# A change to a kernel

A Trainium2 kernel in raw Bass. Each change is traced through the code before it is run; then its result is given, and at the end why.

## The inputs

From the reference program:

~~~python
D_MODEL = 1024
BATCH = 1
SEQ = 512
DEPTH = 1
EPS = 1e-6
NEG_INF = -1e30
DN_HEADS = 4
DN_DK = 128
DN_DV = 128
DN_KEY_W = DN_HEADS * DN_DK
DN_VAL_W = DN_HEADS * DN_DV
DN_CONV = 4
DN_CHUNK = 64
N_DIR = 2
DA_GROUPS = ((128, 1), (512, 4), (2048, 16))
DA_HEADS = 4
DA_HD = 128
DA_W = len(DA_GROUPS) * DA_HEADS * DA_HD
RP_BUCKETS = 32
RP_MAX_DIST = 1024
PEER_HEADS = 8
PEER_NKEYS = 128
PEER_QDIM = 256
PEER_TOPK = 16
PEER_EXPERTS = PEER_NKEYS * PEER_NKEYS
PEER_TOKEN_BLOCK = 128
IN_WIDTHS = (DN_KEY_W, DN_KEY_W, DN_VAL_W, DN_VAL_W, N_DIR * DN_HEADS, N_DIR * DN_HEADS,
             DA_W, DA_W, DA_W, D_MODEL, D_MODEL)
DEPTH_2 = 2
GRID_W = 64
CTX_LEN = 256
HEAD_DIM = 64
GLA_HEADS = 4
NA_HEADS = 6
SWA_HEADS = 6
SWA_KV_HEADS = 2
GLA_W = GLA_HEADS * HEAD_DIM
NA_W = NA_HEADS * HEAD_DIM
SWA_W = SWA_HEADS * HEAD_DIM
SWA_KV_W = SWA_KV_HEADS * HEAD_DIM
MIX_WIDTH = GLA_W + NA_W + SWA_W
GLA_RANK = 16
GLA_TAU = 16.0
GLA_CHUNK = 64
NA_KH = 8
NA_KW = 16
def setup_inputs(seed=0):
    out = dict(first_inputs(seed))
    for name, value in second_inputs(seed + 1).items():
        if name != "x":
            out[name + "_2"] = value
    return out
def setup_inputs(seed=0):
    import zlib
    import numpy as np
    out = dict(_drawn_inputs(seed))
    spreads = {}
    factors = {'dn_out_norm': 3.353,
     'rel_bias': 2.728,
     'norm_final': 2.684,
     'norm_mix_2': 3.917,
     'norm_ffn_2': 2.669,
     'gla_wa2_f_2': 2.932,
     'gla_wa2_b_2': 2.67,
     'gla_norm_2': 7.765,
     'na_rpb_2': 8.0,
     'swa_sink_2': 8.0}
    for name, (base, spread) in spreads.items():
        noise = np.random.default_rng([zlib.crc32(name.encode()), seed]).standard_normal(out[name].shape)
        drawn = base * np.exp(spread * noise) if base else spread * noise
        out[name] = jnp.asarray(drawn.astype(out[name].dtype))
    for name, factor in factors.items():
        out[name] = (out[name] * factor).astype(out[name].dtype)
    return out
~~~

## The kernel

This version passes the check below. Parts that the changes do not touch are left out, as marked.

~~~python
import math
from contextlib import ExitStack, contextmanager
import concourse.bass as bass
import numpy as np
from concourse import mybir
from concourse.alu_op_type import AluOpType as ALU
F32 = mybir.dt.float32
F32R = mybir.dt.float32r
U32 = mybir.dt.uint32
ACT = mybir.ActivationFunctionType
AX = mybir.AxisListType
P = 128
BANK = 512
D = 1024
T = 512
TC = 256
TT = T + TC
KD = D // P
TB = T // P
EPS = 1e-6
MASKED = -1e30
DN_HEADS, DN_CONV, N_DIR = 4, 4, 2
# ... lines 23 to 27 left out
GRID_W, HD = 64, 64
GLA_HEADS, GLA_RANK, GLA_TAU, GLA_CHUNK = 4, 16, 16.0, 64
# ... lines 30 to 52 left out
def stage(k, *names):
    with ExitStack() as cx:
        sems = [cx.enter_context(k.nc.semaphore(n)) for n in names]
        with k.nc.Block(no_gpsimd_drain=True) as block:
            yield (block, *sems)
        clear(k, sems)
@contextmanager
def buffers(k):
    with ExitStack() as cx:
        def sb(name, shape, dt=F32):
            k.uid += 1
            return cx.enter_context(k.nc.sbuf_tensor(f"{name}_{k.uid}", shape, dt))
        yield sb
class Chain:
    def __init__(self, eng, sem):
        self.eng, self.sem, self.n = eng, sem, 0
    def mark(self, ins):
        ins.then_inc(self.sem, 1)
        self.n += 1
        return ins
    def settle(self):
        self.eng.wait_ge(self.sem, self.n)
    def __call__(self, ins):
        self.mark(ins)
        self.settle()
# ... lines 78 to 83 left out
        def _(sp):
            for dst, src in pairs:
                sp.dma_start(dst, src).then_inc(loaded, 16)
            sp.wait_ge(loaded, 16 * len(pairs))
def chunks_of(n):
    return [(c, min(BANK, n - c)) for c in range(0, n, BANK)]
class Ring:
    SLOTS = 4
    def __init__(self, k, cx, sb, width):
        self.raw = sb("w_raw", [P, self.SLOTS, width])
# ... lines 94 to 106 left out
def gemm(k, name, ring, w, banks, plan, act=None, dve=None, extra=None, then=None):
    nc, ps = k.nc, k.ps
# ... lines 109 to 115 left out
    with stage(k, f"{name}_high", f"{name}_low", f"{name}_used", f"{name}_acted",
# ... lines 117 to 151 left out
        def _(eng):
# ... lines 153 to 155 left out
            def turn(i, first):
                for j in range(U):
                    n = splitting(eng, i, j, first)
                    nc.scalar.activation(ring.hi[:, j % 2, 0:n], ring.raw[:, j % Ring.SLOTS, 0:n],
                                         ACT.Copy).then_inc(high, 1)
# ... lines 161 to 166 left out
        def _(eng):
            def evict(tile, slot):
# ... lines 169 to 172 left out
                dve(tile, slot, slot * banks, eng, own).then_inc(evicted, 1)
            def turn(i, first):
                for j in range(U):
                    n = w[j % pieces].shape[2]
                    eng.wait_ge(high, i * U + j + 1)
# ... lines 178 to 211 left out
def split(k, name, x, out, tiles, n):
    nc = k.nc
    hi, lo = out
    with stage(k, f"{name}_high", f"{name}_low") as (block, high, low):
        @block.scalar
        def _(act):
            for t in range(tiles):
                nc.scalar.activation(hi[:, t, 0:n], x[:, t, 0:n], ACT.Copy).then_inc(high, 1)
        @block.vector
        def _(dve):
            for t in range(tiles):
                dve.wait_ge(high, t + 1)
                nc.vector.tensor_tensor(lo[:, t, 0:n], x[:, t, 0:n], hi[:, t, 0:n].bitcast(F32),
                                        ALU.subtract).then_inc(low, 1)
            dve.wait_ge(low, tiles)
def rmsnorm(k, name, x, tiles, n, out, ones, denom, scale, shift=None, groups=None, parts=None,
            root=None, again=False):
    nc, ps = k.nc, k.ps
    groups = groups or [list(range(tiles))]
    order = [t for g in groups for t in g]
    spans = chunks_of(n)
    jobs = [(g, c0, cn) for g in groups for c0, cn in spans]
    paired = all(len(g) % 2 == 0 for g in groups)
# ... lines 235 to 253 stand in the diff
                    for part, c0, cn in token_parts:
                        last = nc.scalar.activation(parts[0][:, t, c0:c0 + cn],
                                                    out[:, t, c0:c0 + cn], ACT.Identity,
                                                    bias=shift(t, part) if shift else 0.0)
                    last.then_inc(high, 1)
        if not again:
            @block.tensor
            def _(pe):
                for j, (g, c0, cn) in enumerate(jobs):
                    before = sum(len(h) for h in groups[:groups.index(g)])
                    if j >= 8:
                        pe.wait_ge(meaned, j - 7)
                    step = 2 if paired else 1
                    for i in range(0, len(g), step):
                        if paired:
                            pe.wait_ge(added, (before + i) // 2 + 1)
                        else:
                            pe.wait_ge(squared, before + i + 1)
# ... lines 272 to 280 stand in the diff
                        nc.gpsimd.tensor_tensor(parts[1][:, t, 0:n], out[:, t, 0:n],
                                                parts[0][:, t, 0:n].bitcast(F32), ALU.subtract)
        @block.vector
        def _(dve):
            if not again:
                if paired:
                    for i in range(0, len(order), 2):
                        a, b = (out[:, t, 0:n] for t in order[i:i + 2])
                        dve.wait_ge(squared, i + 2)
                        nc.vector.tensor_tensor(a, a, b, ALU.add).then_inc(added, 1)
# ... lines 291 to 302 stand in the diff
                    dve.wait_ge(high, j + 1)
                    for part, c0, cn in token_parts:
                        o, hi = out[:, t, c0:c0 + cn], parts[0][:, t, c0:c0 + cn].bitcast(F32)
                        if shift:
                            nc.vector.scalar_tensor_tensor(parts[1][:, t, c0:c0 + cn], o,
                                                           shift(t, part), hi, ALU.add, ALU.subtract)
                        else:
                            nc.vector.tensor_tensor(parts[1][:, t, c0:c0 + cn], o, hi, ALU.subtract)
            for j, t in enumerate(order):
                which = next(i for i, g in enumerate(groups) if t in g)
                for part, c0, cn in token_parts:
                    last = nc.vector.scalar_tensor_tensor(out[:, t, c0:c0 + cn], x[:, t, c0:c0 + cn],
                                                          scale(t, part), root[:, which, c0:c0 + cn],
                                                          ALU.mult, ALU.mult)
                last.then_inc(scaled, 1)
                if parts and j >= 2:
                    low(j - 2)
            if parts:
                for j in range(max(0, len(order) - 2), len(order)):
                    low(j)
def norm_split(k, name, x, n, scale, shift=None, parts=None, root=None, again=False):
    with buffers(k) as sb:
        room = sb("normed", [P, KD, n])
        rmsnorm(k, name, x, KD, n, room, k.ones, D, scale, shift, parts=parts, root=root,
                again=again)
def keep_warm(k, bank, n):
    for _ in range(n):
        k.nc.tensor.matmul(k.ps[:, bank, :], k.ones, k.square, start=True, stop=True)
def attention(k, name, units, dv, nseg, span):
    nc, ps = k.nc, k.ps
# ... lines 333 to 347 left out
    with buffers(k) as sb, stage(k, f"{name}_scored", f"{name}_biased", f"{name}_probs",
# ... lines 349 to 367 left out
        def _(pe):
            def turn_output(f):
                pe.wait_ge(normed, (f + 1) * per)
# ... lines 371 to 373 left out
            for u in range(n_units + LAG + 2):
# ... lines 375 to 384 left out
                if 0 <= u - LAG < n_units:
                    v = u - LAG
                    pe.wait_ge(probs, v + 1)
                    for g in range(begin[v], end[v]):
# ... lines 389 to 396 left out
                        last.then_inc(turned, 1)
                if 0 <= u - LAG - 1 < n_units:
# ... lines 399 to 401 left out
                    wait_from(pe, normed, v)
# ... lines 403 to 406 left out
                    last.then_inc(summed, 1)
                if u >= LAG + 2 and (u - LAG - 2) % per == per - 1:
                    turn_output((u - LAG - 2) // per)
        def keep(eng, g, copy):
            v, j0, n = shared[g]
            eng.wait_ge(turned, g + 1)
            wait_from(eng, summed, v - 1)
# ... lines 414 to 416 left out
        def _(act):
            for u in range(n_units + LAG + 2):
# ... lines 419 to 430 left out
                if u >= LAG + 2 and (u - LAG - 2) % per == per - 1:
# ... lines 432 to 437 left out
                    nc.scalar.activation(o, src, ACT.Copy).then_inc(odone, 1)
        @block.vector
        def _(dve):
            chain = Chain(dve, own)
            for u in range(n_units + LAG + 1):
                if u < n_units:
                    un = units[u]
                    dve.wait_ge(scored, u + 1)
                    wait_from(dve, turned, end[u - LAG - 1] if u > LAG else 0)
# ... lines 447 to 452 left out
                    for i, (at, bank, c0, _, _, bias) in enumerate(cols):
                        n = bias.shape[-1]
                        last = nc.vector.tensor_tensor_reduce(
                            out=s_sb[:, u % (LAG + 1), at:at + n],
                            in0=ps[:, (u % sets) * set_banks + bank, c0:c0 + n], in1=bias,
                            scale=1.0, scalar=-3e38, op0=ALU.add, op1=ALU.max,
# ... lines 459 to 466 left out
                if u > LAG:
                    v = u - LAG - 1
                    dve.wait_ge(summed, v + 1)
# ... lines 470 to 473 left out
                    nc.vector.tensor_scalar(o_sb[:, f % 2, c0:c0 + dv], ps[:, SUM, 0:dv],
                                            inv[:, v:v + 1], None, ALU.mult).then_inc(normed, 1)
def dilated_attention(k, io, x, scale, out):
    nc, ps = k.nc, k.ps
    H, G = DA_HEADS, len(DA_GROUPS)
    reach = [da_reach(g) for g in range(G)]
    spans = [(2 * r + 1) * P for r in reach]
    with buffers(k) as sb:
# ... lines 482 to 486 left out
        with buffers(k) as sb_x:
            xn = split_pair(sb_x, "xn", KD, T)
            norm_split(k, "norm_mix", x, T, scale, parts=xn, root=k.mix_root)
            with weight_ring(k) as ring:
                gemm(k, "da_q", ring, w_q, 1, [[(0, T, terms_of(xn, KD), True, True)]],
                     act=lambda t, s, b: nc.scalar.activation(q[:, t, :], ps[:, b, :], ACT.Copy,
                                                              scale=float(P) ** -0.5), then=w_k)
                gemm(k, "da_k", ring, w_k, 1, [[(0, T, terms_of(xn, KD), True, True)]],
                     act=lambda t, s, b: nc.scalar.activation(kk[:, t, :], ps[:, b, :], ACT.Copy))
            with buffers(k) as sb2, stage(k, "dv_w0", "dv_w1", "dv_bias", "dv_high", "dv_low",
                                          "dv_products", "dv_evicted") \
                    as (block, w0, w1, biased, high, low, products, evicted):
                PARTS, HK = 4, KD // 4
                raw = sb2("raw", [P, 2, HK * BANK])
# ... lines 501 to 504 left out
                def _(sp):
                    for u in range(PARTS * G):
                        wait_from(sp, low, u - 1)
                        g, part_no = divmod(u, PARTS)
                        sp.dma_start(raw[:, u % 2, :],
                                     io["w_dav"][g, :, part_no * HK * BANK:(part_no + 1) * HK * BANK])\
                            .then_inc(arrived[u % 2], 16)
                    sp.dma_start(bias[:, :], io["da_bias"]).then_inc(biased, 16)
                    sp.wait_ge(biased, 16)
                @block.tensor
                def _(pe):
                    for u in range(PARTS * G):
                        g, part_no = divmod(u, PARTS)
                        pe.wait_ge(low, u + 1)
                        for t in range(TB):
# ... lines 520 to 523 left out
                            tok = slice(t * P, (t + 1) * P)
# ... lines 525 to 535 left out
                def _(act):
                    for u in range(PARTS * G + 1):
                        if u < PARTS * G:
                            act.wait_ge(arrived[u % 2], 16 * (u // 2 + 1))
                            wait_from(act, products, (u - 1) * TB)
                            nc.scalar.activation(hi[:, u % 2, :], raw[:, u % 2, :], ACT.Copy)\
                                .then_inc(high, 1)
                        if u and u % PARTS == 0:
                            g = u // PARTS - 1
                            for t in range(TB):
                                j = g * TB + t
                                act.wait_ge(products, (g * PARTS + PARTS - 1) * TB + t + 1)
                                nc.scalar.activation(v[:, t, g * BANK:(g + 1) * BANK],
                                                     ps[:, j % 8, :], ACT.Copy).then_inc(evicted, 1)
                @block.vector
                def _(dve):
                    for u in range(PARTS * G):
                        dve.wait_ge(high, u + 1)
                        nc.vector.tensor_tensor(lo[:, u % 2, :], raw[:, u % 2, :],
                                                hi[:, u % 2, :].bitcast(F32), ALU.subtract)\
                            .then_inc(low, 1)
# ... lines 557 to 570 left out
def gated_delta(k, io, x, scale, out):
    nc, ps = k.nc, k.ps
    H, C = DN_HEADS, 3 * DN_HEADS
    LEFT = DN_CONV // 2
    PADDED = T + DN_CONV - 1
    with buffers(k) as sb:
        z = sb("dn_z", [P, H, T])
        mixed = sb("dn_qkv", [P, C, T])
# ... lines 579 to 582 left out
        cw = sb("dn_conv", [P, C, DN_CONV])
# ... lines 584 to 590 left out
        with buffers(k) as sb2:
            raw = sb2("dn_raw", [P, C, PADDED])
            with stage(k, "pad_done") as (block, padded):
                @block.gpsimd
                def _(pool):
                    nc.gpsimd.memset(raw[:, :, 0:LEFT], 0.0)
                    nc.gpsimd.memset(raw[:, :, LEFT + T:PADDED], 0.0).then_inc(padded, 1)
                    pool.wait_ge(padded, 1)
            w_qkv, w_z = [io["w_dn"][0:C, :, :]], [io["w_dn"][C:C + H, :, :]]
            with buffers(k) as sb3:
                xn = split_pair(sb3, "xn", KD, T)
# ... lines 602 to 609 left out
            with buffers(k) as sb3, stage(k, "dn_conv_done", "dn_silu", "dn_own_dve",
# ... lines 611 to 618 left out
                def _(pe):
                    pe.wait_ge(g_ready, 1)
                    g = gates["g"]
                    for d in range(N_DIR):
                        nc.tensor.matmul(ps[:, 1 + d, 0:TB * H], k.upto[d], g[:, :, d * H:(d + 1) * H],
                                         start=True, stop=True)
                    nc.tensor.matmul(ps[:, 3, 0:TB * N8], k.ones, g[:, :, :], start=True, stop=True)\
                        .then_inc(cum, 1)
                @block.vector
                def _(dve):
# ... lines 629 to 631 left out
                    chain(nc.vector.tensor_tensor(a[:, :, :], ab[:, :, 0:N8],
                                                  dt_bias.unsqueeze(1).broadcast_to([P, TB, N8]),
                                                  ALU.add))
                    nc.vector.tensor_scalar(tmp[:, 1, :, :], a[:, :, :], -1.0, None,
                                            ALU.mult).then_inc(own_dve, 1)
# ... lines 637 to 641 left out
                    chain(nc.vector.scalar_tensor_tensor(tmp[:, 3, :, :], a[:, :, :], 0.0,
                                                         tmp[:, 2, :, :], ALU.max, ALU.add))
                    chain(nc.vector.tensor_tensor(tmp[:, 3, :, :], tmp[:, 3, :, :],
                                                  rate[:, :].unsqueeze(1).broadcast_to([P, TB, N8]),
                                                  ALU.mult))
                    nc.vector.tensor_scalar(gates["g"][:, :, :], tmp[:, 3, :, :], -1.0, None,
                                            ALU.mult).then_inc(g_ready, 1)
                    dve.wait_ge(cum, 1)
                    for d in range(N_DIR):
                        nc.vector.tensor_copy(gates["gcum"][:, :, d * H:(d + 1) * H],
                                              ps[:, 1 + d, 0:TB * H].rearrange("p (t c) -> p t c", t=TB))
                    chain(nc.vector.tensor_copy(gates["decay_all"][:, :, :],
                                                ps[:, 3, 0:TB * N8].rearrange("p (t c) -> p t c", t=TB)))
                    nc.vector.tensor_tensor(tmp[:, 0, :, :], gates["decay_all"][:, :, :],
                                            gates["gcum"][:, :, :], ALU.subtract).then_inc(pre, 1)
# ... lines 657 to 672 stand in the diff
                    nc.scalar.activation(rate[:, :], a_log, ACT.Exp)
                    act.wait_ge(pre, 1)
                    chain(nc.scalar.activation(tmp[:, 0, :, :], tmp[:, 0, :, :], ACT.Exp))
                    nc.scalar.activation(tmp[:, 2, :, :], tmp[:, 0, :, :], ACT.Ln, bias=1.0)\
                        .then_inc(soft, 1)
                    ab = ab_sb
                    nc.scalar.activation(gates["beta"][:, :, :], ab[:, :, N8:2 * N8], ACT.Sigmoid)
                    act.wait_ge(pre, 2)
                    nc.scalar.activation(tmp[:, 1, :, :], gates["gcum"][:, :, :], ACT.Exp)
                    nc.scalar.activation(gates["decay_to_end"][:, :, :], tmp[:, 0, :, :], ACT.Exp)
                    nc.scalar.activation(gates["decay_all"][:, :, :], gates["decay_all"][:, :, :],
                                         ACT.Exp).then_inc(exped, 1)
# ... lines 685 to 702 stand in the diff
                    nc.scalar.activation(dst.rearrange("p a b -> p (a b)"), ps[:, j, :], ACT.Copy)\
                        .then_inc(kept, 1)
            @block.tensor
            def _(pe):
                for c in range(2 * H):
                    pe.wait_ge(squared, c + 1)
                    nc.tensor.matmul(ps[:, c, :], k.ones, sq[:, c, :], start=True, stop=True)\
                        .then_inc(summed, 1)
                pe.wait_ge(normed, 1)
                for j in range(2 * TB):
                    for h in range(H):
                        c = (1 if j < TB else 2) * H + h
                        last = nc.tensor.transpose(ps[:, j, h * P:(h + 1) * P],
                                                   mixed[:, c, (j % TB) * P:(j % TB + 1) * P], k.ident)
# ... lines 717 to 730 stand in the diff
                last.then_inc(normed, 1)
        with buffers(k) as sb2:
            B = N_DIR * TB
            intra = sb2("dn_intra", [P, B, H, P])
            q_dec = sb2("dn_qdec", [P, B, H, P])
            u_all = sb2("dn_u", [P, B, H, P])
            w_all = sb2("dn_w", [P, B, H, P])
            delta_solve(k, mixed, k_tok, v_tok, gates, intra, q_dec, u_all, w_all)
            delta_scan(k, gates, k_tok, intra, q_dec, u_all, w_all, out)
        normed_out = mixed
        one_col = out_norm
        rmsnorm(k, "dn_norm", out, H, T, normed_out[:, 0:H, :], k.ones, P, lambda t, part: one_col,
                groups=[[h] for h in range(H)])
        with stage(k, "dn_gated") as (block, gated):
            @block.vector
            def _(dve):
                nc.vector.tensor_tensor(out[:, :, :], normed_out[:, 0:H, :], z[:, :, :], ALU.mult)\
                    .then_inc(gated, 1)
                dve.wait_ge(gated, 1)
def raw_gates(k, xn, w_ab, out):
    nc, ps = k.nc, k.ps
# ... lines 752 to 775 stand in the diff
    nc, ps = k.nc, k.ps
    H = DN_HEADS
    LEVELS = P.bit_length() - 1
    batches = [(d, t) for t in range(TB) for d in range(N_DIR)]
    G = 4
    with buffers(k) as sb:
# ... lines 782 to 786 left out
        y = mixed[:, 2 * H:3 * H, :].rearrange("p i (h e) -> p i h e", h=H)
        def flat(a):
            return a.rearrange("p a b -> p (a b)")
        def per_head(col):
            return col.unsqueeze(2).broadcast_to([P, H, P])
        def per_tile(m):
            return m.unsqueeze(1).broadcast_to([P, H, P])
        for g0 in range(0, len(batches), G):
# ... lines 795 to 797 left out
            with stage(k, "ds_pre", "ds_diff", "ds_dec", "ds_own", "ds_strict", "ds_pool", "ds_c",
                       "ds_y", "ds_ykept", "ds_z", "ds_x", "ds_uw", "ds_end") as \
                    (block, pre, diffed, decayed, own, strict_ready, pooled, c_ready, y_ready,
                     y_kept, z_ready, x_ready, uw_ready, ended):
                @block.tensor
                def _(pe):
                    for i, (d, t) in group:
                        wait_from(pe, strict_ready, i - 1)
                        tok = slice(t * P, (t + 1) * P)
# ... lines 807 to 855 left out
                def _(pool):
                    for i, (d, t) in group:
                        rows = slice(d * H, (d + 1) * H)
# ... lines 859 to 929 left out
def delta_scan(k, gates, k_tok, intra, q_dec, u_all, w_all, out):
    nc, ps = k.nc, k.ps
    H = DN_HEADS
    with buffers(k) as sb, stage(k, "sc_w", "sc_v", "sc_out", "sc_state", "sc_kept", "sc_s",
# ... lines 934 to 966 left out
        def _(pool):
            for i, (n, d, t) in enumerate(steps[:N_DIR * (TB - 1)]):
                wait_from(pool, s_done, i - 1)
                nc.gpsimd.tensor_tensor(
                    k_dec[:, d, :, :], k_tok[:, t, :, :],
                    gates["decay_to_end"][:, t, d * H:(d + 1) * H].unsqueeze(2)
                    .broadcast_to([P, H, P]), ALU.mult).then_inc(kdec_ready, 1)
        @block.vector
        def _(dve):
            for i, (n, d, t) in enumerate(steps):
# ... lines 977 to 988 left out
                if other < i:
                    dve.wait_ge(out_kept, other + 1)
                    nc.vector.tensor_tensor(o, o, got, ALU.add).then_inc(out_kept, 1)
# ... lines 992 to 1006 left out
def merge_branches(k, io, x, scale, o_dn, o_da):
    nc, ps = k.nc, k.ps
    H = DN_HEADS
    with buffers(k) as sb:
        merged = split_pair(sb, "merged", KD, T)
        with weight_ring(k) as ring, buffers(k) as sb2:
            xn = split_pair(sb2, "xn", KD, T)
            dn, da = split_pair(sb2, "o_dn", H, T), split_pair(sb2, "o_da", H, T)
            norm_split(k, "norm_merge", x, T, scale, parts=xn, root=k.mix_root,
                       again=True)
# ... lines 1017 to 1023 left out
            def dve(tile, s, b, eng, own):
                V = nc.vector
                V.tensor_tensor(part[:, s, 0, :], sig[:, s, 0, :], ps[:, b + 2, :], ALU.mult)
                V.tensor_tensor(part[:, s, 1, :], sig[:, s, 1, :], ps[:, b + 3, :], ALU.mult)\
                    .then_inc(own, 1)
                eng.wait_ge(own, tile * 3 + 1)
                V.tensor_tensor(part[:, s, 0, :], part[:, s, 0, :], part[:, s, 1, :], ALU.add)\
                    .then_inc(own, 1)
                eng.wait_ge(own, tile * 3 + 2)
                V.tensor_copy(merged[0][:, tile, :], part[:, s, 0, :]).then_inc(own, 1)
                eng.wait_ge(own, tile * 3 + 3)
# ... lines 1035 to 1044 left out
class Modulation:
# ... lines 1046 to 1049 left out
        self.k, self.w, self.silu_c, self.b_mod, self.mods = k, io["w_mod"], silu_c, b_mod, mods
    names = ("mod_in0", "mod_in1", "mod_in2", "mod_in3", "mod_used", "mod_kept",
             "mod_turned", "mod_done")
    def rooms(self, sb, sems):
        self.arrived, (self.used, self.kept, self.turned, self.done) = sems[:4], sems[4:]
        self.ring = sb("mod_ring", [P, self.UNITS, KD // self.UNITS * BANK])
        self.rows = sb("mod_rows", [P, 2, BANK])
# ... lines 1057 to 1065 left out
    def multiply(self, pe, c0, n):
        nc, ps = self.k.nc, self.k.ps
        def turn_rows(c, b):
            pe.wait_ge(self.kept, c + 1)
# ... lines 1070 to 1073 left out
            last.then_inc(self.turned, 1)
        def turn(i, first):
            for b in range(2):
                c = c0 + i * 2 + b
                if not (first and b < 2):
                    pe.wait_ge(self.kept, c - 1)
# ... lines 1080 to 1098 left out
    def keep(self, act, c0, n):
        for c in range(c0, c0 + n):
            act.wait_ge(self.used, (c + 1) * self.UNITS)
            wait_from(act, self.turned, c - 1)
            self.k.nc.scalar.activation(self.rows[0:2, c % 2, :], self.k.ps[0:2, self.SUM[c % 2], :],
                                        ACT.Copy).then_inc(self.kept, 1)
    def finish(self, dve):
        dve.wait_ge(self.turned, self.CHUNKS)
        n = self.CHUNKS * BANK // P
        self.k.nc.vector.tensor_tensor(
            self.mods[:, :, :],
            self.k.ps[:, self.TURNED, 0:2 * n].rearrange("p (t c) -> p t c", c=2),
            self.b_mod[:, :].unsqueeze(2).broadcast_to([P, n, 2]), ALU.add).then_inc(self.done, 1)
        dve.wait_ge(self.done, 1)
def experts(k, io, x, xn, modulation):
    nc, ps = k.nc, k.ps
# ... lines 1115 to 1149 left out
                def _(sp):
                    modulation.fetch(sp)
# ... lines 1152 to 1269 left out
    nc, ps = k.nc, k.ps
# ... lines 1271 to 1310 left out
        def _(pe):
            def turn(b, g0, i, first):
                for j in range(BANKS):
                    g = g0 + i * BANKS + j
                    if not first:
                        pe.wait_ge(kept, g - BANKS + 1)
                    pe.wait_ge(hot_ready, g + 1)
                    for m in range(SUB):
                        last = nc.tensor.matmul(ps[:, j, m * P:(m + 1) * P], hot2[:, j % HOTS, m, :],
                                                hot1[:, j % HOTS, m, :], start=True, stop=True)
                    last.then_inc(built, 1)
            turns(pe, turn)
        @block.scalar
        def _(act):
            def turn(b, g0, i, first):
                for j in range(BANKS):
                    act.wait_ge(built, g0 + i * BANKS + j + 1)
                    nc.scalar.activation(
                        room[b % 2][:, :, bass.ds((i * BANKS + j) * SUB, SUB)],
                        ps[:, j, :].rearrange("p (m i) -> p i m", m=SUB), ACT.Copy).then_inc(kept, 1)
            def each_block(b):
                if b >= 2:
                    act.wait_ge(stored[b % 2], 16 * STORES * (b // 2))
            turns(act, turn, each_block)
        @block.sync
        def _(sp):
            n = P // STORES
            for b in range(TB):
                sp.wait_ge(kept, (b + 1) * per_block)
                for s in range(STORES):
                    sp.dma_start(gates[s * n:(s + 1) * n, :, b * BLOCK:(b + 1) * BLOCK]
                                 .rearrange("i p t -> p i t"),
                                 room[b % 2][:, s * n:(s + 1) * n, :]).then_inc(stored[b % 2], 16)
            for b in range(2):
                sp.wait_ge(stored[b], 16 * STORES * (TB // 2))
def expert_products(k, io, x, xn):
    nc, ps = k.nc, k.ps
    GROUP, SLOTS = KD, 4
    groups = P // GROUP
    with buffers(k) as sb, stage(k, *[f"ex_w{s}" for s in range(SLOTS)],
# ... lines 1351 to 1354 left out
        high, low, used, gelued, weighted, added, own = sems[2 * SLOTS:]
        raw = sb("ex_raw", [P, SLOTS, KD * P])
# ... lines 1357 to 1471 left out
    nc, ps = k.nc, k.ps
# ... lines 1473 to 1475 left out
        def _(pe):
            for j, (dst, srcs) in enumerate(jobs):
                wait_from(pe, kept_a if j % 2 == 0 else kept_d, (j - 8) // 2 + 1 if j >= 8 else 0)
                for i, src in enumerate(srcs):
                    last = nc.tensor.transpose(ps[:, j % 8, i * P:(i + 1) * P], src, k.ident)
                last.then_inc(turned, 1)
        @block.scalar
        def _(act):
            for j, (dst, srcs) in enumerate(jobs):
                if j % 2 == 0:
                    act.wait_ge(turned, j + 1)
                    nc.scalar.activation(dst, ps[:, j % 8, 0:len(srcs) * P], ACT.Copy)\
                        .then_inc(kept_a, 1)
        @block.vector
        def _(dve):
            for j, (dst, srcs) in enumerate(jobs):
                if j % 2 == 1:
                    dve.wait_ge(turned, j + 1)
                    nc.vector.tensor_copy(dst, ps[:, j % 8, 0:len(srcs) * P]).then_inc(kept_d, 1)
def linear_attention(k, io, layer, proj, y, n, ctx_out):
    nc, ps = k.nc, k.ps
    C = GLA_CHUNK
# ... lines 1498 to 1503 left out
    with buffers(k) as sb:
# ... lines 1505 to 1509 left out
        with buffers(k) as sb2:
# ... lines 1511 to 1518 left out
            with stage(k, "gl_z", "gl_pre", "gl_exp", "gl_cum", "gl_own", "gl_dec", "gl_end",
# ... lines 1520 to 1522 left out
                def _(pe):
                    for r in range(R):
                        for i, (c0, cn) in enumerate(spans):
                            last = nc.tensor.matmul(ps[:, 2 * r + i, 0:cn], wa[:, r, :],
                                                    proj[0:2 * GLA_RANK, TZ, c0:c0 + cn],
                                                    start=True, stop=True)
                        last.then_inc(z_ready, 1)
# ... lines 1530 to 1565 left out
                def _(act):
# ... lines 1567 to 1574 left out
                    for r in range(R):
                        act.wait_ge(cummed, r + 1)
                        nc.scalar.activation(eb[:, r, :], cum[:, r, :], ACT.Exp, scale=1.0 / GLA_TAU)
                        nc.scalar.activation(tmp[:, r, :], cum[:, r, :], ACT.Exp,
                                             scale=-1.0 / GLA_TAU).then_inc(decayed, 1)
# ... lines 1580 to 1583 left out
            jobs = []
            for t in range(TILES):
                tok = slice(t * P, (t + 1) * P)
# ... lines 1587 to 1597 left out
        with stage(k, "gs_cs", "gs_kept", "gs_zero", "gs_own") as (block, cs_ready, kept, zeroed, own):
            @block.tensor
            def _(pe):
                for j in range(CHUNKS):
                    t, half = divmod(j, P // C)
                    rows = slice(half * C, (half + 1) * C)
# ... lines 1604 to 1612 left out
            def _(act):
                for j in range(CHUNKS):
                    act.wait_ge(cs_ready, j + 1)
                    nc.scalar.activation(cs[:, j, :, :].rearrange("p a b -> p (a b)"),
                                         ps[:, j % 8, 0:R * HD], ACT.Copy).then_inc(kept, 1)
# ... lines 1618 to 1632 left out
        with stage(k, "go_a", "go_mask", "go_own", "go_o", "go_kept") as \
# ... lines 1634 to 1639 left out
            def _(pe):
                for t in range(n_out + 1):
                    if t < n_out:
                        wait_from(pe, masked, t - 1)
                        tok = slice(t * P, (t + 1) * P)
                        for hp in range(2):
                            rows = slice(hp * HD, (hp + 1) * HD)
# ... lines 1647 to 1651 left out
                    if t:
                        v = t - 1
                        pe.wait_ge(masked, v + 1)
                        wait_from(pe, kept, v - 1)
                        for hp in range(2):
                            rows = slice(hp * HD, (hp + 1) * HD)
# ... lines 1658 to 1692 left out
            def _(act):
                for t in range(n_out):
                    act.wait_ge(o_ready, t + 1)
                    for hp in range(2):
                        rows = slice(hp * HD, (hp + 1) * HD)
                        last = nc.scalar.activation(
                            o[rows, :, t * P:(t + 1) * P],
                            ps[rows, 4 + (t % 2) * 2 + hp, 0:FT * P]
                            .rearrange("p (a b) -> p a b", a=FT), ACT.Copy)
                    last.then_inc(kept, 1)
    with buffers(k) as sb2:
# ... lines 1704 to 1707 left out
        with buffers(k) as sb3, stage(k, "gg_silu", "gg_done") as (block, silued, done):
            gate = sb3("gla_gate", [P, FT, n])
            @block.scalar
            def _(act):
                nc.scalar.activation(gate[:, :, :], proj[:, TG_GLA:TG_GLA + FT, 0:n], ACT.Silu)\
                    .then_inc(silued, 1)
            @block.vector
            def _(dve):
                dve.wait_ge(silued, 1)
                nc.vector.tensor_tensor(y[:, 0:FT, 0:n], y[:, 0:FT, 0:n], gate[:, :, :],
                                        ALU.mult).then_inc(done, 1)
                dve.wait_ge(done, 1)
def rotate(k, io, proj):
    nc, ps = k.nc, k.ps
# ... lines 1722 to 1730 left out
            def _(pe):
                for j, t in enumerate(tiles):
                    nc.tensor.matmul(ps[:, j, :], swap[:, :], proj[:, t, 0:T], start=True, stop=True)\
                        .then_inc(swapped, 1)
            @block.vector
            def _(dve):
                chain = Chain(dve, own)
                for j, t in enumerate(tiles):
                    dve.wait_ge(swapped, j + 1)
                    nc.vector.tensor_tensor(tmp[:, j, :], ps[:, j, :], cos_sin[:, 1, :], ALU.mult)
                    chain(nc.vector.tensor_tensor(proj[:, t, 0:T], proj[:, t, 0:T], cos_sin[:, 0, :],
                                                  ALU.mult))
                    chain(nc.vector.tensor_tensor(proj[:, t, 0:T], proj[:, t, 0:T], tmp[:, j, :],
                                                  ALU.add))
def window_attentions(k, io, layer, proj, y, ctx_out):
    NAF = NA_HEADS * HD // P
    with buffers(k) as sb:
# ... lines 1748 to 1755 left out
            def _(dve):
                k.nc.vector.memset(zeros[:, :], 0.0).then_inc(zeroed, 1)
                dve.wait_ge(zeroed, 1)
        load(k, "win_params", [(bias[:, :, :], io["na_bias"][layer, :, :, :]),
                               (masks[:, :], io["swa_mask"]), (sink[:, :], io["swa_sink"][layer, :, :])])
        def grid(tile, part, c0, cols, r0=0, rows=ROWS):
# ... lines 1762 to 1769 left out
            def _(act):
                for f in range(NAF):
                    for b in range(NA_BLOCKS):
                        k.nc.scalar.activation(
                            q_blk[:, f, b, :].rearrange("p (r c) -> p r c", c=NA_QW),
                            grid(TQ_NA + f, everything, b * NA_QW, NA_QW), ACT.Copy)\
                            .then_inc(q_moved, 1)
                act.wait_ge(q_moved, NAF * NA_BLOCKS)
            @block.vector
            def _(dve):
                for f in range(NAF):
                    for b in range(NA_BLOCKS):
                        k.nc.vector.tensor_copy(
                            v_win[:, f, b, :].rearrange("p (r c) -> p r c", c=NA_CB),
                            grid(TV_NA + f, everything, starts[b], NA_CB)).then_inc(v_moved, 1)
                dve.wait_ge(v_moved, NAF * NA_BLOCKS)
        jobs = []
# ... lines 1787 to 1828 left out
        if ctx_out:
            for name, tq, tk, row in (("cna", TQ_NA, TK_NA, 2), ("cswa", TQ_SWA, TK_SWA, 5)):
                units = []
                for n in range(TC // P):
                    for h in range(NA_HEADS):
# ... lines 1834 to 1836 left out
                        tok = slice(T + n * P, T + (n + 1) * P)
# ... lines 1838 to 1848 left out
def diffusion_layer(k, io, layer, x, mod, norms):
    nc, ps = k.nc, k.ps
# ... lines 1851 to 1853 left out
    with buffers(k) as sb:
        scale = sb("scale", [P, 2, KD, 2])
        with stage(k, "mod_scale") as (block, scaled):
            @block.vector
            def _(dve):
                for i, (at, which) in enumerate(((SC1, layer), (SC2, LAYERS + layer))):
                    nc.vector.scalar_tensor_tensor(
                        scale[:, i, :, :], mod[:, at:at + KD, :], 1.0,
                        norms[:, which, :].unsqueeze(2).broadcast_to([P, KD, 2]),
                        ALU.add, ALU.mult).then_inc(scaled, 1)
                dve.wait_ge(scaled, 2)
# ... lines 1865 to 1896 left out
        with weight_ring(k, max(FF_PARTS) * P) as ring, buffers(k) as sb2:
# ... lines 1898 to 1909 left out
            def dve(t, s, b, eng, own):
# ... lines 1911 to 1914 left out
                last.then_inc(own, 1)
                eng.wait_ge(own, t * 2 + 1)
                V.tensor_copy(hidden[0][:, t, :], gated[:, s, :]).then_inc(own, 1)
                eng.wait_ge(own, t * 2 + 2)
# ... lines 1919 to 1933 left out
def add_gated(k, name, ring, w, src, src_tiles, x, mod, gate_row, n, then=None):
    nc, ps = k.nc, k.ps
    spans = chunks_of(n)
    def dve(t, s, b, eng, own):
        for i, (c0, cn) in enumerate(spans):
# ... lines 1939 to 1942 left out
    gemm(k, name, ring, w, len(spans),
         [[(i, cn, terms_of(src, src_tiles, 0, c0, cn), True, True)
           for i, (c0, cn) in enumerate(spans)]], dve=dve, then=then)
def build(nc, io, out, debug=None):
    k = Kit()
    k.nc, k.uid = nc, 0
    with ExitStack() as cx:
        k.ps = cx.enter_context(nc.psum_tensor("psum", [P, 8, BANK], F32))
        sb = cx.enter_context(buffers(k))
# ... lines 1952 to 1961 left out
        x = room[:, :].rearrange("p (t n) -> p t n", n=TT)
        xt = room[:, 0:KD * T].rearrange("p (t n) -> p t n", n=T)
        silu_c = sb("silu_c", [P, KD, 2])
        b_mod = sb("b_mod", [P, LAYERS * 6 * KD])
        mods = sb("mods", [P, LAYERS * 6 * KD, 2])
        load(k, "consts", [(square[:, :, :], io["square"]), (norms[:, :, :], io["norms"]),
                           (xt, io["x"]), (silu_c[:, :, :], io["c"]), (b_mod[:, :], io["b_mod"])])
        k.square = square[:, :, :].rearrange("p a b -> p (a b)")
        k.ident, k.ones, k.ones_half, k.iota = (square[:, i, :] for i in range(4))
        with stage(k, "silu_c") as (block, silued):
            @block.scalar
            def _(act):
                nc.scalar.activation(silu_c[:, :, :], silu_c[:, :, :], ACT.Silu).then_inc(silued, 1)
                act.wait_ge(silued, 1)
        def norm_mix(t, part):
            return norms[:, 0, t:t + 1]
        with buffers(k) as sb2:
            o_da = sb2("o_da", [P, DA_HEADS, T])
# ... lines 1980 to 1992 left out
        with buffers(k) as sb2:
            xn = split_pair(sb2, "xn_ffn", KD, T)
            norm_split(k, "norm_ffn", xt, T, lambda t, part: norms[:, 1, t:t + 1], parts=xn)
            experts(k, io, xt, xn, Modulation(k, io, silu_c, b_mod, mods))
            dump("h2", xt)
        with buffers(k) as sb2:
            xf = sb2("x_first", [P, KD, T])
            rmsnorm(k, "norm_final", xt, KD, T, xf, k.ones, D, lambda t, part: norms[:, 2, t:t + 1])
            with stage(k, "x_back", "ctx_in") as (block, moved, ctx_in):
                @block.sync
                def _(sp):
                    sp.dma_start(x[:, :, T:TT], io["ctx"]).then_inc(ctx_in, 16)
                    sp.wait_ge(ctx_in, 16)
                @block.vector
                def _(dve):
                    nc.vector.tensor_copy(x[:, :, 0:T], xf[:, :, :]).then_inc(moved, 1)
                    dve.wait_ge(moved, 1)
# ... lines 2010 to 2023 left out
                def _(sp):
                    sp.dma_start(out, xo[:, :, :]).then_inc(stored, 16)
                    sp.wait_ge(stored, 16)
# ... lines 2027 to 2167 left out
~~~

## The check

Each version is built for the chip and then run in the instruction-level simulator with its race detector on. The run must end, and the outputs must be finite and agree with the reference within bounds. A version can fail by a data race, a semaphore race, a deadlock, NaN or inf, wrong values, a read of memory that it has not written, or a refusal by the build. The simulator fills memory that was never written with NaN and refuses most reads of bytes that still belong to an earlier tile. The race detector takes semaphore waits and drains, with what follows from them, as order. Queue order serves between TensorE's matmuls and transposes, except in the row-tile case below; on another engine it does not order a compute instruction's write after an earlier compute instruction's read, whatever the distance. It also counts as data races, when nothing orders them, two engines on one PSUM bank and 32-partition quadrant, reads included; two matmuls from different row tiles of one tiling mode into one bank and quadrant; and two Pool instructions in which different Q7 cores both read or both write the same 16 partitions, the cores being counted from each operand's start partition. A wait on an engine's compute instruction covers its earlier compute instructions. Most reads of SBUF or PSUM bytes last written under another tensor's name are refused, padding included.

## Change 1, to the kernel above

~~~diff
--- before.py
+++ after.py
@@ -235,19 +235,15 @@
     token_parts = [(0, 0, min(n, T))] + ([(1, T, n - T)] if n > T else [])
     with buffers(k) as sb, stage(k, f"{name}_squared", f"{name}_added", f"{name}_summed",
                                  f"{name}_meaned", f"{name}_rooted", f"{name}_scaled",
-                                 f"{name}_own", f"{name}_high") as \
-            (block, squared, added, summed, meaned, rooted, scaled, own, high):
+                                 f"{name}_high") as \
+            (block, squared, added, summed, meaned, rooted, scaled, high):
         root = sb("root", [P, len(groups), n]) if root is None else root
         @block.scalar
         def _(act):
             if not again:
                 for t in order:
-                    nc.scalar.activation(out[:, t, 0:n], x[:, t, 0:n], ACT.Square)\
-                        .then_inc(squared, 1)
-                for j, (g, c0, cn) in enumerate(jobs):
-                    r = root[:, groups.index(g), c0:c0 + cn]
-                    act.wait_ge(meaned, j + 1)
-                    nc.scalar.activation(r, r, ACT.Sqrt).then_inc(rooted, 1)
+                    nc.scalar.activation(out[:, t, 0:n], x[:, t, 0:n], ACT.Square,
+                                         scale=float(denom) ** -0.5).then_inc(squared, 1)
             if parts:
                 for j, t in enumerate(order):
                     act.wait_ge(scaled, j + 1)
@@ -272,9 +268,14 @@
                         last = nc.tensor.matmul(ps[:, j % 8, 0:cn], ones, out[:, g[i], c0:c0 + cn],
                                                 start=(i == 0), stop=(i + step == len(g)))
                     last.then_inc(summed, 1)
-        if parts and not shift:
-            @block.gpsimd
-            def _(pool):
+        @block.gpsimd
+        def _(pool):
+            if not again:
+                for j, (g, c0, cn) in enumerate(jobs):
+                    r = root[:, groups.index(g), c0:c0 + cn]
+                    pool.wait_ge(meaned, j + 1)
+                    nc.gpsimd.tensor_scalar(r, r, -0.5, None, ALU.pow).then_inc(rooted, 1)
+            if parts and not shift:
                 for j, t in enumerate(order):
                     if j % 2:
                         pool.wait_ge(high, j + 1)
@@ -291,12 +292,8 @@
                 for j, (g, c0, cn) in enumerate(jobs):
                     dve.wait_ge(summed, j + 1)
                     nc.vector.tensor_scalar(root[:, groups.index(g), c0:c0 + cn], ps[:, j % 8, 0:cn],
-                                            1.0 / denom, EPS, ALU.mult, ALU.add).then_inc(meaned, 1)
-                for j, (g, c0, cn) in enumerate(jobs):
-                    r = root[:, groups.index(g), c0:c0 + cn]
-                    dve.wait_ge(rooted, j + 1)
-                    nc.vector.reciprocal(r, r).then_inc(own, 1)
-                dve.wait_ge(own, len(jobs))
+                                            EPS, None, ALU.add).then_inc(meaned, 1)
+                dve.wait_ge(rooted, len(jobs))
             def low(j):
                 t = order[j]
                 if shift or j % 2 == 0:
@@ -657,16 +654,20 @@
                     dve.wait_ge(exped, 1)
                     chain(nc.vector.tensor_tensor(gates["beta_eg"][:, :, :], tmp[:, 1, :, :],
                                                   gates["beta"][:, :, :], ALU.mult))
-                    for c in range(C):
-                        chain(nc.vector.tensor_scalar(mixed[:, c, :], raw[:, c, 0:T], cw[:, c, 0:1],
-                                                      None, ALU.mult))
-                        for j in range(1, DN_CONV):
-                            ins = nc.vector.scalar_tensor_tensor(mixed[:, c, :], raw[:, c, j:j + T],
-                                                                 cw[:, c, j:j + 1], mixed[:, c, :],
-                                                                 ALU.mult, ALU.add)
+                    for c0 in range(0, C, 4):
+                        for j in range(DN_CONV):
+                            for c in range(c0, c0 + 4):
+                                if j == 0:
+                                    last = nc.vector.tensor_scalar(mixed[:, c, :], raw[:, c, 0:T],
+                                                                   cw[:, c, 0:1], None, ALU.mult)
+                                else:
+                                    last = nc.vector.scalar_tensor_tensor(
+                                        mixed[:, c, :], raw[:, c, j:j + T], cw[:, c, j:j + 1],
+                                        mixed[:, c, :], ALU.mult, ALU.add)
+                                if j == DN_CONV - 1:
+                                    last.then_inc(convolved, 1)
                             if j < DN_CONV - 1:
-                                chain(ins)
-                        ins.then_inc(convolved, 1)
+                                chain(last)
                 @block.scalar
                 def _(act):
                     chain = Chain(act, own_act)
@@ -685,18 +686,21 @@
                     for c in range(C):
                         act.wait_ge(convolved, c + 1)
                         chain.mark(nc.scalar.activation(mixed[:, c, :], mixed[:, c, :], ACT.Silu))
-        with buffers(k) as sb2, stage(k, "l2_sq", "l2_sum", "l2_mean", "l2_root", "l2_own",
+        with buffers(k) as sb2, stage(k, "l2_sq", "l2_sum", "l2_mean", "l2_root",
                                       "l2_ready", "l2_turn", "l2_kept") as \
-                (block, squared, summed, meaned, rooted, own, normed, turned, kept):
+                (block, squared, summed, meaned, rooted, normed, turned, kept):
             sq = sb2("l2_sq", [P, 2 * H, T])
             root = sb2("l2_root", [P, 2 * H, T])
+            @block.gpsimd
+            def _(pool):
+                for c in range(2 * H):
+                    pool.wait_ge(meaned, c + 1)
+                    nc.gpsimd.tensor_scalar(root[:, c, :], root[:, c, :], -0.5, None, ALU.pow)\
+                        .then_inc(rooted, 1)
             @block.scalar
             def _(act):
                 for c in range(2 * H):
                     nc.scalar.activation(sq[:, c, :], mixed[:, c, :], ACT.Square).then_inc(squared, 1)
-                for c in range(2 * H):
-                    act.wait_ge(meaned, c + 1)
-                    nc.scalar.activation(root[:, c, :], root[:, c, :], ACT.Sqrt).then_inc(rooted, 1)
                 for j in range(2 * TB):
                     act.wait_ge(turned, j + 1)
                     dst = (k_tok if j < TB else v_tok)[:, j % TB, :, :]
@@ -717,14 +721,12 @@
                     last.then_inc(turned, 1)
             @block.vector
             def _(dve):
-                chain = Chain(dve, own)
                 for c in range(2 * H):
                     dve.wait_ge(summed, c + 1)
                     nc.vector.tensor_scalar(root[:, c, :], ps[:, c, :], EPS, None, ALU.add)\
                         .then_inc(meaned, 1)
                 for c in range(2 * H):
                     dve.wait_ge(rooted, c + 1)
-                    chain(nc.vector.reciprocal(root[:, c, :], root[:, c, :]))
                     last = nc.vector.scalar_tensor_tensor(
                         mixed[:, c, :], mixed[:, c, :], float(P) ** -0.5 if c < H else 1.0,
                         root[:, c, :], ALU.mult, ALU.mult)
@@ -752,24 +754,30 @@
     N = w_ab.shape[2]
     with buffers(k) as sb:
         w = split_pair(sb, "wab", KD, N)
+        rows = sb("ab_rows", [N, T])
         split(k, "wab", w_ab, w, KD, N)
-        with stage(k, "ab_ready", "ab_kept") as (block, ready, kept):
+        with stage(k, "ab_ready", "ab_rows", "ab_turned", "ab_kept") as \
+                (block, ready, moved, turned, kept):
             @block.tensor
             def _(pe):
+                o = ps[0:N, 0, :]
+                for c in range(KD):
+                    nc.tensor.matmul(o, w[0][:, c, :], xn[0][:, c, :], start=(c == 0), stop=False)
+                    nc.tensor.matmul(o, w[0][:, c, :], xn[1][:, c, :], start=False, stop=False)
+                    last = nc.tensor.matmul(o, w[1][:, c, :], xn[0][:, c, :], start=False,
+                                            stop=(c == KD - 1))
+                last.then_inc(ready, 1)
+                pe.wait_ge(moved, 1)
                 for t in range(TB):
-                    tok = slice(t * P, (t + 1) * P)
-                    o = ps[:, 0, t * N:(t + 1) * N]
-                    for c in range(KD):
-                        nc.tensor.matmul(o, xn[0][:, c, tok], w[0][:, c, :], start=(c == 0),
-                                         stop=False)
-                        nc.tensor.matmul(o, xn[0][:, c, tok], w[1][:, c, :], start=False, stop=False)
-                        last = nc.tensor.matmul(o, xn[1][:, c, tok], w[0][:, c, :], start=False,
-                                                stop=(c == KD - 1))
-                last.then_inc(ready, 1)
+                    last = nc.tensor.transpose(ps[:, 1, t * N:(t + 1) * N],
+                                               rows[:, t * P:(t + 1) * P], k.ident[0:N, 0:N])
+                last.then_inc(turned, 1)
             @block.scalar
             def _(act):
                 act.wait_ge(ready, 1)
-                nc.scalar.activation(out[:, :, :].rearrange("p t c -> p (t c)"), ps[:, 0, 0:TB * N],
+                nc.scalar.activation(rows[:, :], ps[0:N, 0, :], ACT.Copy).then_inc(moved, 1)
+                act.wait_ge(turned, 1)
+                nc.scalar.activation(out[:, :, :].rearrange("p t c -> p (t c)"), ps[:, 1, 0:TB * N],
                                      ACT.Copy).then_inc(kept, 1)
                 act.wait_ge(kept, 1)
 def delta_solve(k, mixed, k_tok, v_tok, gates, intra, q_dec, u_all, w_all):
~~~

### Trace

1. Hunks in order.
 - `rmsnorm` stage: `own` dropped. Seven names stand against seven variables.
 - ACT: `Square` gains `scale=float(denom) ** -0.5`; the `Sqrt` loop goes.
 - Pool: block always present. It runs `pow` -0.5 in place on `root`, incrementing `rooted`, then the former `low` work.
 - DVE: one-op `EPS` add from PSUM; the reciprocal loop goes; `wait_ge(rooted, len(jobs))`.
 - Convolution: loops regrouped by four channels, semaphores `own_dve` and `convolved`.
 - `l2` stage: `own` dropped, Pool `pow` on `root[:, c, :]`, no ACT `Sqrt`, no DVE reciprocal. Seven names, seven variables.
 - `raw_gates`: product transposed into bank 0 partitions 0:N, new buffer `rows` [N, T], transposes into bank 1, new semaphores `moved` and `turned`.

2. Are the `rmsnorm` values the same? The square is now x²/denom. The ones matmul sums it to the mean, and DVE adds `EPS`. The power -0.5 gives 1/sqrt(mean + EPS), what Sqrt and reciprocal gave. For `dn_norm`, denom is P and each group is one head tile, so the scale fits that case too. The argument of the power is at least 1e-6, so no NaN arises. The values agree.

3. Is the order on `root` complete? Take D = 1024, T = 512: one job.
 - DVE waits `summed` 1, writes `root`, increments `meaned` to 1.
 - Pool waits `meaned` 1, reads and writes the same bytes, increments `rooted` to 1.
 - DVE waits `rooted` 1 before any `scalar_tensor_tensor` reads `root`.

 For n = 768 and one group there are two jobs (512, 256), and for `dn_norm` four. Pool raises `rooted` once per job and DVE waits for the full count. Nobody else increments it. Write, rewrite and read are closed by those two waits.

4. Does removing the `own` wait uncover a hazard on `out`? DVE overwrites `out[:, t]`, which ACT wrote, DVE paired-added, and PE read. The chain is `squared` to DVE, `added` to PE, `summed` to DVE, then `meaned` and `rooted`. For the paired add of tiles 6 and 7, `added` 4 is waited on by PE before the last matmul, and DVE waits for that matmul's `summed`. DVE's earlier read of `b` is therefore finished as well. Closed by `dve.wait_ge(summed, j + 1)`.

5. PSUM reuse in `rmsnorm`: PE waits `meaned` at j - 7 from j = 8 on, and `meaned` still sits on the DVE instruction that reads the bank. Pool's new `pow` touches only `root` in SBUF, so the rule that GpSimd cannot access PSUM is kept. The operand covers 128 partitions from 0, so each Q7 core stays on its own sixteen.

6. Can Pool deadlock? Pool does the `pow` loop first, waiting only on `meaned`, then waits on `high`. DVE's `meaned` increments precede its `rooted` wait, and ACT raises `high` after `scaled`, which comes after `rooted`. No cycle. With `again=True` the `pow` is skipped, as are DVE's mean and wait. `mix_root` then holds the inverse root, now written by Pool in the first call and covered by DVE's wait there. `merge_branches` reads the same quantity as before.

7. Convolution, first trip, c0 = 0, j = 0: four `tensor_scalar` write `mixed` 0..3, and `chain(last)` marks and waits on the fourth. Is the wait enough for channels 0 to 2? The check states that a wait on an engine's compute instruction covers its earlier compute instructions. At j = 1 the four updates read those tiles, then settle; j = 2 likewise. At j = 3 each instruction carries `convolved`, channel 0 first, and no chain call follows.

8. Middle trip c0 = 4: j = 0 writes tiles 4..7, disjoint from tiles 0..3, which ACT may be passing through Silu. Last trip c0 = 8 ends with `convolved` 12, the count ACT waits for at c = 11. C = 12 divides by 4. Each instruction carries one increment, since marks fall on j < 3 only. The slice reaches 3 + 512 = 515 = `PADDED`. The arithmetic per channel is in the same order.

9. `l2` stage. DVE writes `root[:, c, :]` and raises `meaned`; Pool waits c + 1, rewrites and raises `rooted`; DVE waits c + 1 and reads. At c = 0, is ACT still reading `mixed[:, 0]`? Its Square raised `squared` 1, PE waited on it, and `summed`, `meaned` and `rooted` follow. At c = 7 the same chain has count 8. No chained DVE result is used within the second loop, so losing `Chain` leaves nothing exposed.

10. PE then waits `normed` 1 before overwriting banks 0 to 7. DVE's eight PSUM reads come before that instruction, and the wait covers them. ACT reaches its keep loop earlier than before, but `act.wait_ge(turned, j + 1)` holds it until bank j is written.

11. `raw_gates` product. `out` is documented as lhsT.T @ rhs: lhsT `w[0][:, c, :]` is [128, N], rhs `xn[0][:, c, :]` is [128, 512], giving [N, 512], exactly one bank. N is 16, from `ab[:, :, N8:2 * N8]` with N8 = 8. The three terms hi·hi, hi·lo, lo·hi match the old set. `start` is true only at c = 0 for the first product, so 24 matmuls accumulate in one group.

12. Transpose. The input `rows[:, t * P:(t + 1) * P]` is [16, 128], and the identity `k.ident[0:16, 0:16]` has contraction 16. The output is [128, 16] at columns t·16. For t = 0, 1, 3 that is 0:16, 16:32, 48:64. All are fp32 into fp32. Each has its row tile at partition 0, so no two differ in row tile within bank 1. Each clears flags of the bank but none accumulates, so earlier columns keep their data.

13. Who writes `rows` before the read? ACT, for all 16 partitions and 512 columns, after `ready` 1; PE waits `moved` 1. PE then raises `turned` on the fourth transpose. ACT waits and reads 64 columns of bank 1, all written. The result at (p, t, c) is `rows[c, t·128 + p]`, the old layout. ACT reads bank 0 while PE is held, so no bank collision. `kept` is still waited on.

14. Space: `rows` adds 2 KiB per partition, while this buffer set is otherwise small. The surrounding total is partly in lines left out. The semaphore name `ab_rows` meets a tensor named with a numeric suffix, so the names differ.

15. Is `ALU.pow` legal on GpSimd `tensor_scalar`? The Trainium skill does not say. The operand is fp32 SBUF with an immediate scalar, and no printed line forbids it. This remains the main uncertainty.

16. Weighing: no ordering, shape or value fault was found. The riskiest new access is DVE's read of `root` after the Pool rewrite, closed by `dve.wait_ge(rooted, len(jobs))` and, in `l2`, by `dve.wait_ge(rooted, c + 1)`. The `rows` round trip is closed by `pe.wait_ge(moved, 1)`. The forecast is that the version passes, with residual doubt on the Pool power operation and unseen space.

Verdict before the run: it passes the check (chance of passing: 85 in 100).

### Result

The version was refused by the build.

~~~text
AssertionError: tensor_scalar on nc.gpsimd: op0=pow and op1=bypass must each be one of bypass, add, subtract, mult, max, min, is_equal, is_gt, is_ge, is_le, is_lt, the Pool engine's TENSOR_SCALAR op set (neuron-cc: NCC_IXCG966 "Instruction engine check failed (Pool)"; a bit-vector op pair is a Vector-engine-only form there, NCC_IBIR766). not_equal and the bit-vector ops run on nc.vector.tensor_scalar; divide, pow, mod and abs_max on neither engine's tensor_scalar
  line 486, in dilated_attention: norm_split(k, "norm_mix", x, T, scale, parts=xn, root=k.mix_root)
  line 323, in norm_split: rmsnorm(k, name, x, KD, n, room, k.ones, D, scale, shift, parts=parts, root=root,
  line 271, in rmsnorm: @block.gpsimd
  line 277, in _: nc.gpsimd.tensor_scalar(r, r, -0.5, None, ALU.pow).then_inc(rooted, 1)
~~~

## Trying a fix

The build refuses op0=pow in `nc.gpsimd.tensor_scalar(r, r, -0.5, None, ALU.pow)`. The message's Pool list runs from bypass to is_lt without pow, and it adds that pow runs on neither engine's tensor_scalar, so moving the line to `nc.vector` would not help. The change set this off when it put one power in place of Sqrt and reciprocal. The call path ends at the first use, `norm_mix`; the `l2` stage holds the same slip on `root[:, c, :]`. A repair must supply the inverse root with supported operations. ACT's Sqrt followed by DVE's reciprocal stood in the passing kernel; the reciprocal needs its `own` count back, because DVE then reads its own result. The scaled Square, the one-op `EPS` add, the regrouped convolution and the transposed `raw_gates` product stay.

~~~diff
--- before.py
+++ after.py
@@ -236,6 +236,6 @@
     with buffers(k) as sb, stage(k, f"{name}_squared", f"{name}_added", f"{name}_summed",
                                  f"{name}_meaned", f"{name}_rooted", f"{name}_scaled",
-                                 f"{name}_high") as \
-            (block, squared, added, summed, meaned, rooted, scaled, high):
+                                 f"{name}_own", f"{name}_high") as \
+            (block, squared, added, summed, meaned, rooted, scaled, own, high):
         root = sb("root", [P, len(groups), n]) if root is None else root
         @block.scalar
@@ -245,4 +245,8 @@
                     nc.scalar.activation(out[:, t, 0:n], x[:, t, 0:n], ACT.Square,
                                          scale=float(denom) ** -0.5).then_inc(squared, 1)
+                for j, (g, c0, cn) in enumerate(jobs):
+                    r = root[:, groups.index(g), c0:c0 + cn]
+                    act.wait_ge(meaned, j + 1)
+                    nc.scalar.activation(r, r, ACT.Sqrt).then_inc(rooted, 1)
             if parts:
                 for j, t in enumerate(order):
@@ -269,12 +273,7 @@
                                                 start=(i == 0), stop=(i + step == len(g)))
                     last.then_inc(summed, 1)
-        @block.gpsimd
-        def _(pool):
-            if not again:
-                for j, (g, c0, cn) in enumerate(jobs):
-                    r = root[:, groups.index(g), c0:c0 + cn]
-                    pool.wait_ge(meaned, j + 1)
-                    nc.gpsimd.tensor_scalar(r, r, -0.5, None, ALU.pow).then_inc(rooted, 1)
-            if parts and not shift:
+        if parts and not shift:
+            @block.gpsimd
+            def _(pool):
                 for j, t in enumerate(order):
                     if j % 2:
@@ -294,5 +293,9 @@
                     nc.vector.tensor_scalar(root[:, groups.index(g), c0:c0 + cn], ps[:, j % 8, 0:cn],
                                             EPS, None, ALU.add).then_inc(meaned, 1)
-                dve.wait_ge(rooted, len(jobs))
+                for j, (g, c0, cn) in enumerate(jobs):
+                    r = root[:, groups.index(g), c0:c0 + cn]
+                    dve.wait_ge(rooted, j + 1)
+                    nc.vector.reciprocal(r, r).then_inc(own, 1)
+                dve.wait_ge(own, len(jobs))
             def low(j):
                 t = order[j]
@@ -687,19 +690,16 @@
                         act.wait_ge(convolved, c + 1)
                         chain.mark(nc.scalar.activation(mixed[:, c, :], mixed[:, c, :], ACT.Silu))
-        with buffers(k) as sb2, stage(k, "l2_sq", "l2_sum", "l2_mean", "l2_root",
+        with buffers(k) as sb2, stage(k, "l2_sq", "l2_sum", "l2_mean", "l2_root", "l2_own",
                                       "l2_ready", "l2_turn", "l2_kept") as \
-                (block, squared, summed, meaned, rooted, normed, turned, kept):
+                (block, squared, summed, meaned, rooted, own, normed, turned, kept):
             sq = sb2("l2_sq", [P, 2 * H, T])
             root = sb2("l2_root", [P, 2 * H, T])
-            @block.gpsimd
-            def _(pool):
-                for c in range(2 * H):
-                    pool.wait_ge(meaned, c + 1)
-                    nc.gpsimd.tensor_scalar(root[:, c, :], root[:, c, :], -0.5, None, ALU.pow)\
-                        .then_inc(rooted, 1)
             @block.scalar
             def _(act):
                 for c in range(2 * H):
                     nc.scalar.activation(sq[:, c, :], mixed[:, c, :], ACT.Square).then_inc(squared, 1)
+                for c in range(2 * H):
+                    act.wait_ge(meaned, c + 1)
+                    nc.scalar.activation(root[:, c, :], root[:, c, :], ACT.Sqrt).then_inc(rooted, 1)
                 for j in range(2 * TB):
                     act.wait_ge(turned, j + 1)
@@ -722,4 +722,5 @@
             @block.vector
             def _(dve):
+                chain = Chain(dve, own)
                 for c in range(2 * H):
                     dve.wait_ge(summed, c + 1)
@@ -728,4 +729,5 @@
                 for c in range(2 * H):
                     dve.wait_ge(rooted, c + 1)
+                    chain(nc.vector.reciprocal(root[:, c, :], root[:, c, :]))
                     last = nc.vector.scalar_tensor_tensor(
                         mixed[:, c, :], mixed[:, c, :], float(P) ** -0.5 if c < H else 1.0,
~~~

No printed line uses pow after the patch. Each `root` slice passes through `meaned`, `rooted` and `own` before it is read, as in the passing kernel, and both stages again unpack eight semaphores. No buffer is added by the patch. The refusal came early in the build, so the regrouped convolution and the `rows` transposes in `raw_gates` have not yet been tried; a refusal, a race or a space shortage there is the remaining risk, but none is visible. Chance of passing: 86 in 100.

The patched version passed the check.

The run confirms that the build accepts the printed version without the Pool power and that its outputs pass, though it was not run on a chip. The patch cures the fault for the check and adds no order beyond the passing kernel's. It gives up the single-power inverse root: `Sqrt`, `reciprocal` and `own` return in `rmsnorm` and `l2`. The scaled `Square`, the regrouped convolution and the `rows` path stay; the run tested none of them alone.

## Why change 1 failed

The set of operations belongs to one instruction on one engine, and the build tests it when the instruction is created, before any order or value counts. The rule comes from the refusal itself. Before the change these lines were protected because the inverse root used forms that the build accepts: `nc.scalar.activation` with `ACT.Sqrt`, then `nc.vector.reciprocal`. Semaphores, shapes and values play no part.

On a chip. The build refuses this version, so no program exists and nothing reaches a chip.

The trace in hindsight. Step 15 reached the right place and asked "Is `ALU.pow` legal on GpSimd `tensor_scalar`?", then closed on "no printed line forbids it". Step 16 counted that as residual doubt and forecast a pass. Step 2 had already built its value argument on the power running.

The code did give a warning. The printed Pool arithmetic of the passing kernel is `ALU.subtract` and `ALU.mult`, both in `tensor_tensor`, and no printed line there uses `ALU.pow` or a Pool `tensor_scalar`. The new instruction was thus unproven in both its form and its operation, and an unproven form calls for more doubt than a missing prohibition removes.

The findings on the convolution in steps 7 and 8 and on `raw_gates` in steps 11 to 13 agree with the code but for one sentence, and the patched version keeps those parts and passed. Step 8 says "Each instruction carries one increment", which is false: of the twelve instructions of a trip with j below 3, only the three given to `chain(last)` carry one. No instruction carries two, which is what the step needed. The patched version sends the root through ACT and DVE again, and not through Pool as steps 3, 6 and 9 traced it. Step 14 formed no total; the refusal was not about space.

To carry over. When a change gives an engine's instruction an ALU operation that the passing code never uses in it, check that operation against the op set of that exact instruction on that engine. The absence of a printed prohibition is not a permission: Pool's `tensor_scalar` refuses pow, and so does the Vector engine's.
